# A change to a kernel

A Trainium2 kernel in Tile. Each change is traced through the code before it is run; then its result is given, and at the end why.

## The inputs

From the reference program:

~~~python
D_MODEL = 1024
BATCH = 1
SEQ = 1024
DEPTH = 1
MEM_LEN = 256
HEAD_DIM = 64
NSA_HEADS = 8
NSA_GROUPS = 2
NSA_HPG = NSA_HEADS // NSA_GROUPS
NSA_WIDTH = NSA_HEADS * HEAD_DIM
KV_WIDTH = NSA_GROUPS * HEAD_DIM
CMP_BLOCK = 32
CMP_STRIDE = 16
CMP_HIDDEN = 256
SLC_BLOCK = 64
SLC_TOPK = 16
WINDOW = 512
NSA_Q_BLOCK = 64
FORCE = 1e6
CONV_WIDTH = 512
CONV_KSIZE = 31
MEM_HEADS = 4
MEM_HEAD_DIM = 128
MEM_WIDTH = MEM_HEADS * MEM_HEAD_DIM
N_BRANCH = 3
D_FF = -(-8 * D_MODEL // (3 * 256)) * 256
IN_COLS = NSA_WIDTH + 6 * KV_WIDTH + 3 * NSA_HEADS + 2 * CONV_WIDTH + MEM_WIDTH + N_BRANCH * D_MODEL
RMS_EPS = 1e-6
LN_EPS = 1e-5
kernel_name = "nsa_conformer_memxattn_gated_hybrid"
_drawn_inputs = setup_inputs
def setup_inputs(seed: int = 0) -> dict:
    key = jax.random.key(seed)
    k = jax.random.split(key, 24)
    f32 = jnp.float32
    L = DEPTH
    def nrm(kk, shape, fan_in):
        return jax.random.normal(kk, shape, f32) * (fan_in ** -0.5)
    def gain(kk, shape):
        return 1.0 + 0.02 * jax.random.normal(kk, shape, f32)
    def small(kk, shape):
        return 0.01 * jax.random.normal(kk, shape, f32)
    return {
        "x": jax.random.normal(k[0], (BATCH, SEQ, D_MODEL), f32),
        "mem": jax.random.normal(k[1], (BATCH, MEM_LEN, D_MODEL), f32),
        "norm_mix": gain(k[2], (L, D_MODEL)),
        "w_in": nrm(k[3], (L, D_MODEL, IN_COLS), D_MODEL),
        "nsa_qk_norm": gain(k[4], (L, 4, HEAD_DIM)),
        "cmp_pos": 2.0 * small(k[5], (L, 2, CMP_BLOCK, HEAD_DIM)),
        "cmp_w1": nrm(k[6], (L, 2, CMP_BLOCK * HEAD_DIM, CMP_HIDDEN), CMP_BLOCK * HEAD_DIM),
        "cmp_w2": nrm(k[7], (L, 2, CMP_HIDDEN, HEAD_DIM), CMP_HIDDEN),
        "w_nsa_out": nrm(k[8], (L, NSA_WIDTH, D_MODEL), NSA_WIDTH),
        "conv_w": nrm(k[9], (L, CONV_KSIZE, 1, CONV_WIDTH), CONV_KSIZE),
        "conv_b": small(k[10], (L, CONV_WIDTH)),
        "conv_ln_g": gain(k[11], (L, CONV_WIDTH)),
        "conv_ln_b": small(k[12], (L, CONV_WIDTH)),
        "w_conv_out": nrm(k[13], (L, CONV_WIDTH, D_MODEL), CONV_WIDTH),
        "norm_mem": gain(k[14], (L, D_MODEL)),
        "w_mem_kv": nrm(k[15], (L, D_MODEL, 2 * MEM_WIDTH), D_MODEL),
        "mem_qk_norm": gain(k[16], (L, 2, MEM_HEAD_DIM)),
        "w_mem_out": nrm(k[17], (L, MEM_WIDTH, D_MODEL), MEM_WIDTH),
        "w_out": nrm(k[18], (L, D_MODEL, D_MODEL), D_MODEL),
        "norm_ffn": gain(k[19], (L, D_MODEL)),
        "w_gate": nrm(k[20], (L, D_MODEL, D_FF), D_MODEL),
        "w_up": nrm(k[21], (L, D_MODEL, D_FF), D_MODEL),
        "w_down": nrm(k[22], (L, D_FF, D_MODEL), D_FF),
    }
def setup_inputs(seed=0):
    import zlib
    import numpy as np
    out = dict(_drawn_inputs(seed))
    spreads = {}
    factors = {'norm_mix': 6.408,
     'nsa_qk_norm': 8.0,
     'cmp_pos': 31.723,
     'conv_b': 39.999,
     'conv_ln_g': 32.906,
     'conv_ln_b': 182.206,
     'norm_mem': 8.0,
     'mem_qk_norm': 8.0,
     'norm_ffn': 14.336}
    for name, (base, spread) in spreads.items():
        noise = np.random.default_rng([zlib.crc32(name.encode()), seed]).standard_normal(out[name].shape)
        drawn = base * np.exp(spread * noise) if base else spread * noise
        out[name] = __import__('jax').numpy.asarray(drawn.astype(out[name].dtype))
    for name, factor in factors.items():
        out[name] = (out[name] * factor).astype(out[name].dtype)
    return out
~~~

## The kernel

This version passes the check below. Parts that the changes do not touch are left out, as marked.

~~~python
from contextlib import ExitStack
import concourse.bass as bass
import concourse.tile as tile
from concourse import mybir
from concourse.masks import make_identity
from concourse._compat import with_exitstack
F32 = mybir.dt.float32
F32R = mybir.dt.float32r
BF16 = mybir.dt.bfloat16
AF = mybir.ActivationFunctionType
OP = mybir.AluOpType
AX = mybir.AxisListType
PSUM = bass.MemoryType.PSUM
DRAM = bass.MemoryType.DRAM
P = 128
S = 1024
D = 1024
NT = S // P
KT = D // P
FF = 2816
MEM = 256
NEG = -1.0e30
BIG = 3.0e38
RMS_EPS = 1e-6
LN_EPS = 1e-5
C_Q, C_KC, C_VC, C_KV, C_G, C_A, C_AG, C_QM, C_GM = 0, 512, 640, 768, 1280, 1304, 1816, 2328, 2840
TAPS = 31
FILL, TAP = 2000000, 1000000
ORDER = mybir.DependencyInfo(mybir.DependencyClass.NoSync, mybir.DependencyReason.DATA)
N_EARLY = 12
WB, LAG, SPREAD = 6, 4, 97
TAP_LEAD = 12
N_MAIN, N_W, N_F = 16, 3, 2
@with_exitstack
def hybrid_layer_kernel(
    ctx: ExitStack, tc, x, mem, norm_mix, w_in, nsa_qk_norm, cmp_pos, cmp_w1, cmp_w2, w_nsa_out,
    conv_w, conv_b, conv_ln_g, conv_ln_b, w_conv_out, norm_mem, w_mem_kv, mem_qk_norm, w_mem_out,
    w_out, norm_ffn, w_gate, w_up, w_down, out,
):
    nc = tc.nc
    x, mem, out = x[0], mem[0], out[0]
    w_in, w_mem_kv, w_out = w_in[0], w_mem_kv[0], w_out[0]
    w_gate, w_up, w_down = w_gate[0], w_up[0], w_down[0]
    cp = ctx.enter_context(tc.tile_pool(name="consts", bufs=1))
    slabs = ctx.enter_context(tc.tile_pool(name="slabs", bufs=N_MAIN))
    wsp = ctx.enter_context(tc.tile_pool(name="wsp", bufs=N_W))
    wfp = ctx.enter_context(tc.tile_pool(name="wfp", bufs=N_F))
    stage = ctx.enter_context(tc.tile_pool(name="stage", bufs=2))
    t4p = ctx.enter_context(tc.tile_pool(name="t4p", bufs=4))
    t2p = ctx.enter_context(tc.tile_pool(name="t2p", bufs=6))
    fstp = ctx.enter_context(tc.tile_pool(name="fstp", bufs=1))
    fzp = ctx.enter_context(tc.tile_pool(name="fzp", bufs=2))
    smp = ctx.enter_context(tc.tile_pool(name="smp", bufs=12))
    cnt = [3, 3, 1]
    psp = [ctx.enter_context(tc.tile_pool(name=f"psp{i}", bufs=c, space=PSUM)) for i, c in enumerate(cnt)]
    pfp = ctx.enter_context(tc.tile_pool(name="pfp", bufs=8 - sum(cnt), space=PSUM))
    drp = ctx.enter_context(tc.tile_pool(name="drp", bufs=1, space=DRAM))
    count = [0]
    def nm(s):
        count[0] += 1
        return f"{s}_{count[0]}"
    def slab(shape, dt=F32R):
        return slabs.tile([P] + shape, dt, tag="slab", name=nm("slab"))
    def wslab(shape, dt=F32R):
        return wsp.tile([P] + shape, dt, tag="wsl", name=nm("wsl"))
    def fslab(shape, dt=F32R):
        return wfp.tile([P] + shape, dt, tag="fsl", name=nm("fsl"))
    turn = [0, 0, 0]
    def anyslab(shape, dt=F32R):
        turn[0] += 1
        return (fslab if turn[0] % 5 in (2, 4) else wslab)(shape, dt)
    def t4(shape, dt=F32):
        return t4p.tile([P] + shape, dt, tag="t4", name=nm("t4"))
    def t2(shape, dt=F32, p=P):
        return t2p.tile([p] + shape, dt, tag="t2", name=nm("t2"))
    def small(n):
        if n > 8:
            return smp.tile([P, n], F32, tag="smw", name=nm("smw"), bufs=3)
        return smp.tile([P, n], F32, tag="sm", name=nm("sm"))
    order = [i for j in range(max(cnt)) for i, c in enumerate(cnt) if j < c]
    def bank(shape, dt=F32, p=P, at=None):
        if at is None:
            turn[1] += 1
            at = order[turn[1] % len(order)]
        return psp[at].tile([p] + shape, dt, tag=f"ps{at}", name=nm("ps"))
    def fbank(shape, dt=F32, p=P):
        return pfp.tile([p] + shape, dt, tag="pf", name=nm("pf"))
    def anybank(shape, dt=F32, p=P):
        turn[2] += 1
        j = turn[2] % 8
        return fbank(shape, dt, p) if j == 7 else bank(shape, dt, p, order[j])
    def const(shape, dt, name, p=P):
        return cp.tile([p] + shape, dt, tag=name, name=name)
    class low:
        def __init__(self, by):
            self.by = by
        def __enter__(self):
            self.was = tc.cur_priority
            tc.cur_priority = self.was + self.by
        def __exit__(self, *a):
            tc.cur_priority = self.was
    def sub(eng, o, a, b):
        eng.tensor_tensor(o, a, b, op=OP.subtract)
    def split(hi, lo, src, eng=None):
        m = nc.scalar.copy(hi, src)
        return m, (eng or nc.vector).tensor_tensor(lo, src, hi.bitcast(F32), op=OP.subtract)
    roots = []
    def recip_rms(ss, n, eps, w):
        r = small(w)
        roots.append(nc.scalar.activation(r, ss, AF.Sqrt, scale=1.0 / n, bias=eps).ins)
        q = small(w)
        nc.vector.reciprocal(q, r)
        return q
    products = []
    def mm(o, a, b, start, stop):
        m = nc.tensor.matmul(o, a, b, start=start, stop=stop)
        n = 1
        for d in o.shape[1:]:
            n *= d
        products.append((m.ins, n if a.dtype == F32R else 4 * n))
        return m
    def mm3(o, ah, al, bh, bl, start, stop):
        first = mm(o, ah, bh, start, False)
        mm(o, ah, bl, False, False)
        mm(o, al, bh, False, stop)
        return first
    warm = small(1)
    nc.vector.memset(warm, 1.0)
    nc.scalar.activation(warm, warm, AF.Sqrt)
# ... lines 130 to 140 left out
    nc.gpsimd.affine_select(strip[:, 640:], strip[:, 640:], pattern=[[-1, P]], base=0, channel_multiplier=1,
                            compare_op=OP.is_ge, fill=NEG)
    cmask = const([NT, 64], BF16, "cmask")
    nc.gpsimd.memset(cmask, 0.0)
    nc.gpsimd.affine_select(cmask, cmask, pattern=[[P, NT], [-16, 64]], base=-31, channel_multiplier=1,
                            compare_op=OP.is_ge, fill=NEG)
    rowok = const([1], F32, "rowok")
    nc.gpsimd.memset(rowok, 1.0)
    nc.gpsimd.affine_select(rowok, rowok, pattern=[[0, 1]], base=-31, channel_multiplier=1,
                            compare_op=OP.is_ge, fill=0.0)
# ... lines 151 to 159 left out
    vcmp = const([2, P], F32R, "vcmp")
    zd = drp.tile([3, KT, P, S], F32, tag="zd", name="zd")
    ud = drp.tile([4, P, S], F32, tag="ud", name="ud")
    od = drp.tile([4, P, S], F32, tag="od", name="od")
    md = drp.tile([4, P, S], F32, tag="md", name="md")
    qraw = drp.tile([2, NT, P, 512], F32, tag="qraw", name="qraw")
    gcol = const([2 * KT], F32, "gcol")
    def follow(m, i, why):
        tc.add_manual_dep(m.ins, i.name, ORDER, reason=why)
    his = []
    def norm_row(v, after=None):
        ss = small(1)
        m = nc.scalar.activation(t2([D], BF16), v, AF.Square, accum_out=ss)
        if after is not None:
            follow(m, after, "squares between casts")
        r = recip_rms(ss, D, RMS_EPS, 1)
        nc.vector.tensor_scalar(v, v, r, None, op0=OP.mult)
    def turn_pair(src, g0, dests, after=None):
        for kp in range(4):
            b = turned_pair([src[:, tt, :] for tt in range(2)], kp, after)
            hi, lo = dests(kp)
            for kk in range(2):
                g = gcol[:, g0 + 2 * kp + kk:g0 + 2 * kp + kk + 1]
                his.append(nc.scalar.activation(hi[:, kk], b[:, kk], AF.Copy, scale=g).ins)
                nc.vector.scalar_tensor_tensor(lo[:, kk], b[:, kk], g, hi[:, kk].bitcast(F32), op0=OP.mult,
                                               op1=OP.subtract)
    def turned_pair(js, kp, after=None):
        b = bank([2, 256])
        for kk in range(2):
            k = 2 * kp + kk
            for tt in range(2):
                m = nc.tensor.transpose(b[:, kk, tt * P:(tt + 1) * P], js[tt][:, k * P:(k + 1) * P], ident)
                if after is not None:
                    follow(m, after, "tiles by turns with products")
        return b
    XN = [[None] * 4 for _ in range(2)]
    def xn(hl, k, half, a=0, b=512):
        return XN[half][k // 2][:, hl, k % 2, a:b]
    def rows2(src, r0):
        xs = slab([2, D], F32)
        for tt in range(2):
            nc.sync.dma_start(xs[:, tt, :], src[r0 + tt * P:r0 + (tt + 1) * P, :])
        return xs
    def rows_x(tp):
        for tt in range(2):
            norm_row(xin[tp][:, tt, :], his[-1] if tp else None)
    def turn_x(tp):
        half, q = tp // 2, tp % 2
        if q == 0:
            for kp in range(4):
                XN[half][kp] = slab([2, 2, 512])
        turn_pair(xin[tp], 0, lambda kp: tuple(XN[half][kp][:, hl, :, q * 256:(q + 1) * 256] for hl in range(2)),
                  products[-1][0] if tp else None)
    def unit(src, shape, alloc=wslab, eng=None, load=False):
        if alloc is fslab:
            st = fstp.tile([P] + shape, F32, tag="fst", name=nm("fst"))
        else:
            st = stage.tile([P] + shape, F32, tag="st", name=nm("st"))
        ld = nc.sync.dma_start(st, src)
        w = alloc([2] + shape)
        split(w[:, 0], w[:, 1], st, eng)
        return (w, ld.ins) if load else w
    def col_unit(w, c0, n=P, alloc=wslab, eng=None, load=False):
        return unit(w[:, c0:c0 + n].rearrange("(k p) c -> p k c", p=P), [w.shape[0] // P, n], alloc, eng,
                    load)
    def row_units(w, c0, alloc=wslab, eng=None):
        return [unit(w[u * 512:(u + 1) * 512, c0:c0 + 256].rearrange("(k p) c -> p k c", p=P), [4, 256], alloc, eng)
                for u in range(2)]
    def chan_proj(w, half, act=xn, n=P, alloc=bank):
        o = alloc([512])
        for k in range(KT):
            mm3(o[:n], w[:, 0, k, :], w[:, 1, k, :], act(0, k, half), act(1, k, half), k == 0, k == KT - 1)
        return o
    def tok_proj(ws, tp, act=xn, alloc=bank, between=None):
        o = alloc([2, 256])
        for tt in range(2):
            if tt == 1 and between is not None:
                between()
            t = 2 * tp + tt
            half, a = t // 4, (t % 4) * P
            for k in range(KT):
                w = ws[k // 4]
                mm3(o[:, tt, :], act(0, k, half, a, a + P), act(1, k, half, a, a + P), w[:, 0, k % 4, :],
                    w[:, 1, k % 4, :], k == 0, k == KT - 1)
        return o
    def wide_unit(w, c0, u, alloc=wslab):
        st = stage.tile([P, 2, 512], F32, tag="st", name=nm("st"))
        nc.sync.dma_start(st, wide_rows(w, c0, u))
        if alloc is t4:
            w_ = (t4([2, 512], F32R), t4([2, 512], F32R))
        else:
            w_ = alloc([2, 2, 512])
            w_ = (w_[:, 0], w_[:, 1])
        split(w_[0], w_[1], st)
        return w_
    def wide_rows(w, c0, u):
        return w[u * 256:(u + 1) * 256, c0:c0 + 512].rearrange("(k p) c -> p k c", p=P)
# ... lines 257 to 270 left out
    def queries(ws, t, j, stat):
        h = stat.shape[2]
        ps = wide_proj(ws, t)
        raw, sq = t2([512]), t2([h, 512 // h])
        m = nc.scalar.copy(raw, ps)
        if j == 0:
            follow(m, roots[-1], "behind the next rows' roots")
        nc.sync.dma_start(qraw[j, t], raw)
        nc.scalar.activation(sq, ps.rearrange("p (h d) -> p h d", h=h), AF.Square)
        nc.vector.tensor_reduce(stat[:, t, :], sq, axis=AX.X, op=OP.add)
    def stat_rms(stat):
        nc.scalar.activation(stat, stat, AF.Sqrt, scale=stat.shape[2] / 512.0, bias=RMS_EPS)
        nc.vector.reciprocal(stat, stat)
    def heads_norm(v, qn):
        a, h, d = v.shape[1:]
        sq = t2([a, h, d])
        nc.scalar.activation(sq, v, AF.Square)
        ss = small(a * h)
        nc.vector.tensor_reduce(ss, sq.rearrange("p a h d -> p (a h) d"), axis=AX.X, op=OP.add)
        r = recip_rms(ss, d, RMS_EPS, a * h)
        rb = r.rearrange("p (a h) -> p a h", a=a)[:, :, :, None].to_broadcast([P, a, h, d])
        nc.vector.tensor_tensor(qn, v, rb, op=OP.mult)
    def gain_mul(t, g):
        a, h, d = t.shape[1:]
        nc.vector.tensor_tensor(t, t, g[:, None, None, :].to_broadcast([P, a, h, d]), op=OP.mult)
# ... lines 296 to 344 left out
    def tap(ct, s):
        u, acc = U[ct][:, 0], U[ct][:, 1]
        if s == 0:
            return nc.vector.tensor_scalar(acc, u, cw[:, ct, 30:31], cw[:, ct, 31:32], op0=OP.mult, op1=OP.add)
        return nc.vector.scalar_tensor_tensor(acc[:, s:], u[:, :S - s], cw[:, ct, 30 - s:31 - s], acc[:, s:],
                                              op0=OP.mult, op1=OP.add)
# ... lines 351 to 363 left out
    st = stage.tile([P, KT, 24], F32, tag="st", name=nm("st"))
# ... lines 365 to 382 left out
    def compress_in(kind, c0):
# ... lines 384 to 393 left out
        AB = slab([2, 8, 2, 64], F32)
        A, B = AB[:, 0], AB[:, 1]
# ... lines 396 to 401 left out
    def compress(kind, A, B):
# ... lines 403 to 413 left out
        return hT
    def compress_out(kind, hT, after=None):
        o = bank([64])
        for j in range(2):
# ... lines 418 to 433 left out
        nc.scalar.copy(vcmp[64:], vcmp[:64].bitcast(F32))
    def turn_keys(cat, after):
        b = bank([P], F32R)
        follow(nc.tensor.transpose(b, cat.rearrange("p a d -> p (a d)"), identr), after, "turned behind products")
        nc.vector.tensor_copy(klast[:, :, 0:64], b.rearrange("p (g c) -> p g c", g=2).bitcast(F32))
# ... lines 439 to 446 left out
    MN = [slab([2, 4, 256]) for _ in range(2)]
    turn_pair(xs, KT, lambda kp: tuple(MN[kp // 2][:, hl, 2 * (kp % 2):2 * (kp % 2) + 2, :] for hl in range(2)))
    def mn(hl, k, half, a, b):
        return MN[k // 4][:, hl, k % 4, a:b]
    KM = slab([2, 4, 256])
    VM = slab([2, 2, 512])
    for hp in range(2):
# ... lines 454 to 465 left out
    for hp in range(2):
# ... lines 467 to 469 left out
    def mem_qT(hp, tp):
# ... lines 471 to 480 left out
        QM = t4([2, 2, 256], F32R)
        split(QM[:, 0], QM[:, 1], b)
        return QM
    def mem_softmax(hp, tp, QM):
        pm = t4([2, 2, 256])
        mx, nb, den, rec = small(4), small(4), small(4), small(4)
# ... lines 487 to 495 left out
        for tt in range(2):
            for h in range(2):
                j = 2 * tt + h
                nc.scalar.activation(pm[:, tt, h, :], bs[tt][:, h, :], AF.Exp, scale=msc, bias=nb[:, j:j + 1],
                                     accum_out=den[:, j:j + 1])
        nc.vector.reciprocal(rec, den)
        for tt in range(2):
            for h in range(2):
                j = 2 * tt + h
                nc.gpsimd.tensor_scalar(pm[:, tt, h, :], pm[:, tt, h, :], rec[:, j:j + 1], 1.0,
                                        op0=OP.mult, op1=OP.mult)
        return pm
    def mem_out(hp, tp, pm, after=None):
        pts = []
        for mb in range(2):
            b = bank([2, 256])
            for h in range(2):
                for tt in range(2):
                    m = nc.tensor.transpose(b[:, h, tt * P:(tt + 1) * P], pm[:, tt, h, mb * P:(mb + 1) * P], ident)
                    if after is not None:
                        follow(m, after, "last tiles behind the next products")
            ph, pl = t2([2, 256], F32R), t2([2, 256], F32R)
            split(ph, pl, b)
            pts.append((ph, pl))
        o = bank([2, 256])
        for h in range(2):
            hh = 2 * hp + h
# ... lines 523 to 529 left out
    def mem_attention(hp, ws):
        QM, pm = {0: mem_qT(hp, 0)}, {}
        for tp in range(5):
            if tp < 3:
                QM[tp + 1] = mem_qT(hp, tp + 1)
            if tp < 4:
                pm[tp] = mem_softmax(hp, tp, QM[tp])
                queries(ws, 4 * hp + tp, 1, rqn)
            if 0 < tp < 4 or tp == 4 and hp == 0:
                mem_out(hp, tp - 1, pm[tp - 1])
        return pm[3]
    ws = [wide_unit(w_in, C_Q, u, alloc=slab if u == 3 else wslab) for u in range(4)]
    mem_attention(0, ws)
    pm3 = mem_attention(1, ws)
    stat_rms(rqn)
    KSW = [slab([2, S]) for _ in range(2)]
    nc.vector.tensor_copy(KSW[0][:, :, 0:64], klast[:, :, 0:64].bitcast(F32))
    def key_cols(s, t):
        if s == 1:
            return KSW[1][:, :, t * P:(t + 1) * P]
        return klast if t == NT - 1 else KSW[0][:, :, 64 + t * P:64 + (t + 1) * P]
    VSW = [slab([NT, 2, P]) for _ in range(2)]
    ws = [wide_unit(w_in, C_KV, u, alloc=t4 if u == 3 else wslab) for u in range(4)]
    def keys(t, cat):
        b = bank([2, 2, P], F32R)
        for j in range(4):
            nc.tensor.transpose(b[:, j // 2, j % 2, :], cat[:, j].rearrange("p a d -> p (a d)"), identr)
        for s in range(2):
            nc.vector.tensor_copy(key_cols(s, t), b[:, s].bitcast(F32))
    last = None
    for t in range(NT):
        v = wide_proj(ws, t).rearrange("p (s a g d) -> p s a g d", s=2, a=2, g=2)
        if t == 0:
            mem_out(1, 3, pm3, products[-1][0])
        kn = t2([2, 2, 64])
        heads_norm(v[:, :, 0], kn)
        nc.vector.tensor_tensor(kn, kn, gn[:, 2:4, None, :].to_broadcast([P, 2, 2, 64]), op=OP.mult)
        cat = t2([4, 2, 64], F32R)
        split(cat[:, :, 0, :], cat[:, :, 1, :], kn.rearrange("p s g d -> p (s g) d"))
        for s in range(2):
            split(VSW[s][:, t, :, 0:64], VSW[s][:, t, :, 64:128], v[:, s, 1])
        if last is not None:
            keys(t - 1, last)
        last = cat
    keys(NT - 1, last)
    with low(TAP):
        along = products[first_tap:]
        total, run, j = sum(n for _, n in along), 0, 0
        for m, n in along:
            while j < len(taps) and run * (len(taps) + TAP_LEAD) >= j * total:
                tc.add_manual_dep(tap(*taps[j]).ins, m.name, ORDER, reason="taps along the projections")
                j += 1
            run += n
    for ct in range(4):
        nc.sync.dma_start(ud[ct], U[ct][:, 1])
    def balanced(n):
        return [n] if n <= 4 else [n - n // 2, n // 2]
    def softmax_tail(i, g, br, h0, den, tiles):
        n = len(tiles)
        rec = small(n)
        nc.vector.reciprocal(rec, den)
        if br == 0 and i == 0:
            nc.vector.tensor_scalar(rec, rec, rowok, None, op0=OP.mult)
        for h in range(n):
            c0 = (4 * g + h0 + h) * 3 + br
            nc.gpsimd.tensor_scalar(tiles[h], tiles[h], rec[:, h:h + 1], gsb[:, i, c0:c0 + 1], op0=OP.mult, op1=OP.mult)
    QS, OB, QN, PC, anchors = {}, {}, {}, {}, []
    def load_q(i):
        QN[i] = t2([8, 64])
        nc.sync.dma_start(QN[i].rearrange("p h d -> p (h d)"), qraw[1, i])
        nc.vector.tensor_tensor(QN[i], QN[i], rqn[:, i, :, None].to_broadcast([P, 8, 64]), op=OP.mult)
    def chunks(i, br):
        if br == 2:
            k0, out = max(0, i - 4), []
            for n in balanced(i + 1 - k0):
                out.append((KSW[1], k0 * P, 0, n))
                k0 += n
            return out
        front = i + 1 if i < 3 else (2 if i < 5 else 3)
        out, at = [(KSW[0], 0, 64, front)], front
        while at < min(i + 1, NT - 1):
            n = min(i + 1, NT - 1) - at
            out.append((KSW[0], 64 + at * P, 0, n))
            at += n
        if i == NT - 1:
            out.append((klast, 0, 0, 1))
        return out
    def scores(i, g, br, hp):
        if br == 1 and hp == 0:
            if g == 0 and i + 1 < NT:
                load_q(i + 1)
            qd = t2([4, 2, 64])
            nc.gpsimd.tensor_tensor(qd, QN[i][:, 4 * g:4 * g + 4, None, :].to_broadcast([P, 4, 2, 64]),
                                    gn[:, 0, None, None, :].to_broadcast([P, 4, 2, 64]), op=OP.mult)
            b = bank([4, P], at=1)
            for h in range(4):
                nc.tensor.transpose(b[:, h, :], qd[:, h].rearrange("p a d -> p (a d)"), ident)
            QT = stage.tile([P, 2, 4, P], F32R, tag="st", name=nm("qt"))
            split(QT[:, 0], QT[:, 1], b)
            QS[(i, g)] = QT
            pc = t2([4, 64])
            PC[(i, g)] = [pc[:, h, :] for h in range(4)]
        QT, short = QS[(i, g)], PC[(i, g)]
        nb = i + 1 - (0 if br == 1 else max(0, i - 4))
        turn[0] += 1
        pt = (wslab if turn[0] % 5 < 3 else slab)([2, S], F32)
        tiles = [pt[:, h, :nb * P] for h in range(2)]
        mn_, den = small(8), small(4)
        parts = chunks(i, br)
        for h in range(2):
            hh = 2 * hp + h
            o, last = 0, None
            for ci, (K, c0, lead, n) in enumerate(parts):
                w = lead + n * P
                b = bank([512], at=0)[:, :w]
                mm(b, QT[:, 0, hh, :], K[:, g, c0:c0 + w], True, False)
                mm(b, QT[:, 1, hh, :], K[:, g, c0:c0 + w], False, True)
                if lead:
                    a_ = mn_[:, 6 + h:7 + h]
                    nc.vector.tensor_tensor_reduce(short[hh], b[:, :lead], cmask[:, i, :], op0=OP.add, op1=OP.min,
                                                   scale=-0.125, scalar=BIG, accum_out=a_)
                    nc.scalar.activation(short[hh], short[hh], AF.Exp, scale=-1.0, bias=a_,
                                         accum_out=den[:, 2 + h:3 + h])
                if ci == len(parts) - 1:
                    m = strip[:, 768 - n * P:]
                elif br == 2:
                    m = strip[:, :n * P]
                else:
                    m = strip[:, P:(n + 1) * P]
                acc = mn_[:, 3 * h + ci:3 * h + ci + 1]
                nc.vector.tensor_tensor_reduce(tiles[h][:, o:o + n * P], b[:, lead:], m, op0=OP.add, op1=OP.min,
                                               scale=-0.125, scalar=BIG if last is None else last, accum_out=acc)
                last = acc
                o += n * P
            nc.scalar.activation(tiles[h], tiles[h], AF.Exp, scale=-1.0, bias=last, accum_out=den[:, h:h + 1])
        if br == 1:
            softmax_tail(i, g, 0, 2 * hp, den[:, 2:4], short[2 * hp:2 * hp + 2])
        softmax_tail(i, g, br, 2 * hp, den[:, 0:2], tiles)
        return tiles
    def values(u, tiles):
        i, g, br, hp = u
        if br == 0:
            OB[0] = bank([4, P], at=2)
        o = OB[0]
        if br == 0:
            b = bank([4, P], at=1)
            for h in range(4):
                nc.tensor.transpose(b[:64, h, :], tiles[h], ident)
            pt = t2([4, P], F32R)
            split(pt[:64], pt[64:], b[:64])
            m = mm(o.rearrange("p h q -> p (h q)"), vcmp[:, g, :], pt.rearrange("p h q -> p (h q)"), True, False)
            anchors.append((3, m.ins))
            return
        V = VSW[br - 1]
        k0 = 0 if br == 1 else max(0, i - 4)
        nb = i + 1 - k0
        oh = o[:, 2 * hp:2 * hp + 2, :].rearrange("p h q -> p (h q)")
        for j0 in range(0, nb, 2):
            js = range(j0, min(j0 + 2, nb))
            b = bank([2, 2, P], at=1)
            pt = t4([2, 2, 2 * P], F32R)
            for j in js:
                for h in range(2):
                    nc.tensor.transpose(b[:, j - j0, h, :], tiles[h][:, j * P:(j + 1) * P], ident)
            n = len(js)
            bv = b.rearrange("p j h q -> p j (h q)")
            split(pt[:, 0, :n], pt[:, 1, :n], bv[:, :n])
            for j in js:
                for hl in range(2):
                    m = mm(oh, V[:, k0 + j, g, :], pt[:, hl, j - j0, :], False,
                           br == 2 and hp == 1 and j == nb - 1 and hl == 1)
        anchors.append((WB + nb, m.ins))
        if br == 2 and hp == 1:
            bot = t2([2, 2, P], p=64)
            nc.scalar.copy(bot, o[64:128].rearrange("p (a b) q -> p a b q", b=2))
            oT = t2([2, P])
            for par in range(2):
                nc.vector.tensor_tensor(oT[par * 64:(par + 1) * 64],
                                        o[0:64].rearrange("p (a b) q -> p a b q", b=2)[:, :, par, :],
                                        bot[:, :, par, :], op=OP.add)
            nc.sync.dma_start(od[2 * g:2 * g + 2, :, i * P:(i + 1) * P].rearrange("h p t -> p h t"), oT)
    load_q(0)
    ahead = []
    for i in range(NT):
        for g in range(2):
            for br, hp in ((1, 0), (1, 1), (2, 0), (2, 1)):
                if len(ahead) >= LAG:
                    for u_ in ahead.pop(0):
                        values(*u_)
                now = [((i, g, br, hp), scores(i, g, br, hp))]
                if (br, hp) == (1, 0):
                    now.insert(0, ((i, g, 0, 0), PC[(i, g)]))
                ahead.append(now)
    for us_ in ahead:
        for u_ in us_:
            values(*u_)
    late = (3 * KT - N_EARLY) * 2 * KT
    total = sum(w_ for w_, _ in anchors)
    spread, run = [], 0
    for w_, ins in anchors:
        run += w_
        while len(spread) < min(late, late * run * 100 // (total * SPREAD)):
            spread.append(ins)
    with low(FILL):
        for n_ in range(3 * KT):
            b_, d_ = n_ // KT, n_ % KT
            w = col_unit(w_in, C_GM + b_ * D + d_ * P, alloc=fslab,
                         eng=nc.vector if n_ < N_EARLY else nc.gpsimd)
            for h_ in range(2):
                ps = fbank([512])
                for k in range(KT):
                    first = mm3(ps, w[:, 0, k, :], w[:, 1, k, :], xn(0, k, h_), xn(1, k, h_), k == 0, k == KT - 1)
                    j = ((n_ - N_EARLY) * 2 + h_) * KT + k
                    if j >= 0:
                        tc.add_manual_dep(first.ins, spread[j].name, ORDER, reason="spread over the attention")
                z = fzp.tile([P, 512], F32, tag="fz", name=nm("fz"))
                nc.scalar.copy(z, ps)
                nc.sync.dma_start(zd[b_, d_, :, h_ * 512:(h_ + 1) * 512], z)
    def layer_norm(units):
        U = [slab([2, S], F32) for _ in range(4)]
        for ct in range(4):
            nc.sync.dma_start(U[ct][:, 1], ud[ct])
        def sum4(part):
            for a, b_ in ((0, 1), (2, 3), (0, 2)):
                i0 = U[a][:, part] if (a, b_) != (0, 2) else U[0][:, 0]
                i1 = U[b_][:, part] if (a, b_) != (0, 2) else U[2][:, 0]
                nc.vector.tensor_tensor(U[a][:, 0], i0, i1, op=OP.add)
                yield
        halves = [slice(half * 512, (half + 1) * 512) for half in range(2)]
        yield from sum4(1)
        for c in halves:
            pm_ = anybank([512])
            mm(pm_, ones, U[0][:, 0, c], True, True)
            for ct in range(4):
                nc.vector.tensor_tensor(U[ct][:, 1, c], U[ct][:, 1, c], pm_, op=OP.subtract)
# ... lines 765 to 769 left out
        for c in halves:
            pv = anybank([512])
            mm(pv, ones, U[0][:, 0, c], True, True)
            rs = t2([512])
            nc.scalar.activation(rs, pv, AF.Sqrt, scale=1.0, bias=LN_EPS)
            nc.vector.reciprocal(rs, rs)
            yield
            for ct in range(4):
                nc.vector.tensor_tensor(U[ct][:, 1, c], U[ct][:, 1, c], rs, op=OP.mult)
                if ct % 2:
                    yield
        for ct in range(4):
            nc.scalar.activation(U[ct][:, 0], U[ct][:, 1], AF.Silu, scale=cw[:, ct, 32:33], bias=cw[:, ct, 33:34])
            w = slab([2, S])
            split(w[:, 0], w[:, 1], U[ct][:, 0])
            units.append(w)
            yield
    acc = [slab([2, S], F32) for _ in range(4)]
    MG = [[None] * 4 for _ in range(2)]
    branches = ((2, w_mem_out), (0, w_nsa_out), (1, w_conv_out))
    nxt, conv = [unit(md[k], [S], alloc=slab) for k in range(4)], []
    steps = layer_norm(conv)
    for n_, (br, wt) in enumerate(branches):
        ins = nxt
        for dp in range(4):
            w = unit(wt[0, :, dp * 256:(dp + 1) * 256].rearrange("(k p) c -> p k c", p=P), [4, 256], alloc=anyslab)
            if dp == 2 and n_ == 0:
                nxt = [unit(od[k], [S], alloc=slab) for k in range(4)]
            elif n_ == 1:
                nxt = conv
            for d_ in (2 * dp, 2 * dp + 1):
                for _ in range(n_ + 1):
                    next(steps, None)
                wc = (d_ % 2) * P
                zz = t4([S])
                nc.sync.dma_start(zz, zd[br, d_])
                nc.scalar.activation(zz, zz, AF.Sigmoid)
                for half in range(2):
# ... lines 808 to 820 left out
                    if n_ == 2:
# ... lines 822 to 824 left out
                        split(m[:, 0, d_ % 2, :], m[:, 1, d_ % 2, :], a)
    def mg(hl, k, half, a, b):
        return MG[half][k // 2][:, hl, k % 2, a:b]
    hd = drp.tile([4, P, 2, D], F32, tag="hd", name="hd")
    FH = FF // P // 2
    ad = drp.tile([FF // P, P, S], F32, tag="ad", name="ad")
    ads = drp.tile([4, FH, P, 512], F32, tag="ads", name="ads")
    def emit_act(f, half, a):
        nc.sync.dma_start(ad[f][:, half * 512:(half + 1) * 512], a)
    def left_low(f, a0, a1):
        s_ = t2([512])
        sub(nc.gpsimd, s_, a0, a1)
        nc.sync.dma_start(ads[2, f], s_)
    def left_high(f, a0, a1):
        k = f - FH
        s_ = slab([4, 512], F32)
        nc.sync.dma_start(s_[:, 0], ad[k][:, 512:])
        nc.sync.dma_start(s_[:, 1], ad[k][:, :512])
        nc.gpsimd.tensor_tensor(s_[:, 0], a1, s_[:, 0], op=OP.add)
        sub(nc.gpsimd, s_[:, 1], s_[:, 0], s_[:, 1])
        sub(nc.gpsimd, s_[:, 2], a0, s_[:, 1])
        nc.sync.dma_start(ads[0, k], s_[:, 0])
        nc.sync.dma_start(ads[1, k], s_[:, 1])
        nc.sync.dma_start(ads[3, k], s_[:, 2])
    def gate_up(f):
        return [col_unit(w, f * P, alloc=anyslab) for w in (w_gate, w_up)]
    def plain(f, half, w):
        pg = chan_proj(w[0], half, alloc=anybank)
        s_ = t2([512])
        nc.scalar.activation(s_, pg, AF.Silu)
        pu = chan_proj(w[1], half, alloc=anybank)
        nc.vector.tensor_tensor(s_, pu, s_, op=OP.mult)
        emit_act(f, half, s_)
        return s_
    T = [[None] * 2 for _ in range(4)]
    raw, held, last = [None, None], [[], []], []
    def sb_fz():
        return fzp.tile([P, 2, 256], F32, tag="fz", name=nm("fz"))
    js = [[None] * 2 for _ in range(4)]
    def scale_h(t):
        ss = small(1)
        nc.vector.tensor_tensor(ss, sq2[t][:, 0:1], sq2[t][:, 1:2], op=OP.add)
        r = recip_rms(ss, D, RMS_EPS, 1)
        js[t // 2][t % 2] = t4([D])
        nc.vector.scalar_tensor_tensor(js[t // 2][t % 2], H[t // 2][:, t % 2, :], r, gff, op0=OP.mult, op1=OP.mult)
    def norm_h(tp):
# ... lines 871 to 875 left out
        at = []
        def turned(kp):
            b = turned_pair(js[tp], kp)
            at.append(split(XN[half][kp][:, 0, :, c], XN[half][kp][:, 1, :, c], b))
            return b
        def keep(n, j, v, c=c):
            if T[n][j] is None:
                T[n][j] = slab([2, 2, 512])
            two = split(T[n][j][:, 0, :, c], T[n][j][:, 1, :, c], v)
            if last:
                for pair_ in last:
                    for m, behind in zip(two, pair_):
                        tc.add_manual_dep(m.ins, behind.ins.name, ORDER, reason="sums' parts behind the rows'")
# ... lines 889 to 915 left out
    H = [None] * 4
    gff = fstp.tile([P, D], F32, tag="fst", name="gff")
    nc.sync.dma_start(gff, norm_ffn.to_broadcast([P, D]))
    sq2 = [small(2) for _ in range(NT)]
    def out_units(c):
        return [unit(w_out[u * 256:(u + 1) * 256, c * 512:(c + 1) * 512].rearrange("(k p) c -> p k c", p=P), [2, 512],
                     alloc=anyslab) for u in range(4)]
    nxt = out_units(0)
    for c in range(2):
# ... lines 925 to 928 left out
        for t in range(NT):
            tp, tt = t // 2, t % 2
            half, a = t // 4, (t % 4) * P
            if c == 0 and tt == 0:
                H[tp] = slab([2, D], F32)
            xr = t2([512])
            nc.sync.dma_start(xr, x[t * P:(t + 1) * P, cs])
# ... lines 936 to 940 left out
            h = H[tp][:, tt, cs]
            nc.vector.tensor_tensor(h, ps, xr, op=OP.add)
            nc.scalar.activation(xr, h, AF.Square, accum_out=sq2[t][:, c:c + 1])
            if c == 1:
                if t == NT - 1:
                    w0.append(col_unit(w_up, 0, alloc=anyslab, eng=nc.gpsimd))
                scale_h(t)
                if tt == 1:
# ... lines 949 to 956 left out
    def pieces(f):
        st = []
        for w in (w_gate, w_up):
            r = stage.tile([P, 2, 4, P], F32, tag="st", name=nm("st"))
            nc.sync.dma_start(r, w[:, f * P:(f + 1) * P].rearrange("(u k p) c -> p u k c", p=P, u=2))
            st.append(r)
        g, u = st
        s12, s34 = t4([2, 4, P]), t4([2, 4, P])
        gp = nc.gpsimd
        gp.tensor_tensor(s12[:, 0], u[:, 0], u[:, 1], op=OP.add)
        sub(gp, s12[:, 1], s12[:, 0], g[:, 0])
        sub(gp, s34[:, 0], g[:, 0], u[:, 0])
        sub(gp, s34[:, 1], g[:, 1], s12[:, 1])
        if f % 2 == 0:
            A, S12, S34 = (wslab([2, 2, 4, P]) for _ in range(3))
            U = fstp.tile([P, 2, 4, P], F32R, tag="fst", name=nm("u2"))
            U = (U[:, 0], U[:, 1])
        else:
            A, S12, S34 = (al([2, 2, 4, P]) for al in (fslab, fslab, slab))
            U = tuple(fzp.tile([P, 4, P], F32R, tag="fz", name=nm("u2")) for _ in range(2))
        split(A[:, 0], A[:, 1], g)
        split(S12[:, 0], S12[:, 1], s12)
        split(U[0], U[1], u[:, 1])
        split(S34[:, 0], S34[:, 1], s34)
        return A, S12, S34, U
    def product(w, o):
        ps = anybank([512])
        for k in range(4):
            mm3(ps, w(0, k), w(1, k), o(0, k), o(1, k), k == 0, k == 3)
        return ps
    def seven(f, A, S12, S34, U):
        def wt(t, n_):
            return lambda hl, k: t[:, hl, n_, k, :]
        def xb(half, u):
            return lambda hl, k: xn(hl, 4 * u + k, half)
        def ts(n_):
            return lambda hl, k: T[n_][k // 2][:, hl, k % 2, :]
        def plus(o, a_, b_):
            nc.vector.tensor_tensor(o, a_, b_, op=OP.add)
        p1, c11, u4, c22, c21 = (t2([512]) for _ in range(5))
        nc.scalar.copy(p1, product(wt(A, 0), xb(0, 0)))
        plus(c11, product(wt(A, 1), xb(0, 1)), p1)
        nc.scalar.activation(c11, c11, AF.Silu)
        plus(p1, product(wt(S12, 1), ts(1)), p1)
        p5 = product(wt(S12, 0), ts(0))
        plus(u4, p5, p1)
        plus(u4, product(wt(S34, 1), xb(1, 1)), u4)
        nc.scalar.activation(u4, u4, AF.Silu)
        plus(p1, product(wt(S34, 0), ts(2)), p1)
        plus(c22, p5, p1)
        nc.gpsimd.tensor_tensor(u4, u4, c22, op=OP.mult)
        emit_act(f, 1, u4)
        plus(c21, product(lambda hl, k: U[hl][:, k, :], ts(3)), p1)
        nc.gpsimd.tensor_tensor(c11, c11, c21, op=OP.mult)
        emit_act(f, 0, c11)
        (left_low if f < FH else left_high)(f, c11, u4)
    w = pieces(1)
    for f in range(1, FF // P):
        nxt = pieces(f + 1) if f + 1 < FF // P else None
        seven(f, *w)
        w = nxt
    cols = [slice(0, 512), slice(512, 1024)]
    chain = [slab([2, 2, 512], F32) for _ in range((FH + 1) // 2)]
    pools = ([0, 0, 0, 2], [1, 1, 1, None])
    X, Y = [[fbank([512]) if i is None else bank([512], at=i) for i in at] for at in pools]
    H = [slab([2, D], F32) for _ in range(4)]
    def ch(k):
        return chain[k // 2][:, k % 2]
    def src2():
        turn[0] += 1
        if turn[0] % 3:
            return t4([2, 512])
        return stage.tile([P, 2, 512], F32, tag="st", name=nm("st"))
    def wq(k, kh, dh):
        f = kh * FH + k
        return w_down[f * P:(f + 1) * P, cols[dh]]
    def aq(k, th, kh):
        return ad[kh * FH + k][:, cols[th]]
    def pair(dst, left, right):
        nc.sync.dma_start(dst[:, 0], left)
        nc.sync.dma_start(dst[:, 1], right)
        return dst
    def one(src):
        r = t2([512])
        nc.sync.dma_start(r, src)
        return r
    def p1(k):
        if k in (3, 5, 7, 9):
            tp = (k - 3) // 2
            nc.sync.dma_start(H[tp], hd[tp])
        return pair(src2(), aq(k, 0, 0), wq(k, 0, 0))
    def p5(k):
        c = pair(ch(k), ads[0, k], wq(k, 0, 1))
        sub(nc.vector, c[:, 1], c[:, 1], one(wq(k, 0, 0)))
        return c
    def p6(k):
        c = ch(k)
        nc.sync.dma_start(c[:, 0], ads[1, k])
        sub(nc.vector, c[:, 1], one(wq(k, 1, 1)), c[:, 1])
        return c
    def p3(k):
        return pair(src2(), ads[3, k], wq(k, 1, 1))
    def p7(k):
        c = pair(src2(), ads[2, k], wq(k, 1, 1))
        sub(nc.vector, c[:, 1], c[:, 1], one(wq(k, 0, 1)))
        return c
    def p2(k):
        return pair(src2(), aq(k, 0, 1), wq(k, 1, 0))
    def p4(k):
        c = pair(src2(), aq(k, 1, 1), wq(k, 1, 0))
        sub(nc.vector, c[:, 1], c[:, 1], ch(k)[:, 1])
        return c
    def product(B, srcs, start, last=False):
        def operand(k):
            s_ = srcs(k)
            o = anyslab([2, 2, 512])
            split(o[:, 0], o[:, 1], s_)
            return o
        def run(k, t, o):
            r = slice(t * P, (t + 1) * P)
            ah, al, bh, bl = o[:, 0, 0, r], o[:, 1, 0, r], o[:, 0, 1], o[:, 1, 1]
            for j, (a_, b_) in enumerate(((ah, bh), (ah, bl), (al, bh))):
                nc.tensor.matmul(B[t], a_, b_, start=start and k == 0 and j == 0, stop=k == FH - 1 and j == 2,
                                 skip_group_check=True)
        n_last = 4 if last else 0
        for k in range(FH - n_last):
            o = operand(k)
            for t in range(4):
                run(k, t, o)
        if last:
            rest = [(k, operand(k)) for k in range(FH - n_last, FH)]
            for t in range(4):
                for k, o in rest:
                    run(k, t, o)
    def into(B, th, dh, final):
        for t in range(4):
            tp = 2 * (t // 2) + th
            h = H[tp][:, t % 2, cols[dh]]
            nc.vector.tensor_tensor(h, B[t], h, op=OP.add)
            if final:
                r0 = tp * 256 + t % 2 * P
                nc.sync.dma_start(out[r0:r0 + P, cols[dh]], h)
    product(X, p1, True)
    into(X, 0, 0, False)
    product(Y, p5, True)
    into(Y, 1, 1, False)
    product(X, p6, False)
    into(X, 0, 1, False)
    product(Y, p3, False)
    into(Y, 0, 1, True)
    product(X, p7, False)
    into(X, 1, 1, True)
    product(Y, p2, True)
    into(Y, 0, 0, True)
    product(X, p4, False, True)
    into(X, 1, 0, True)
_INS = ["x", "mem", "norm_mix", "w_in", "nsa_qk_norm", "cmp_pos", "cmp_w1", "cmp_w2", "w_nsa_out", "conv_w", "conv_b",
        "conv_ln_g", "conv_ln_b", "w_conv_out", "norm_mem", "w_mem_kv", "mem_qk_norm", "w_mem_out", "w_out",
        "norm_ffn", "w_gate", "w_up", "w_down"]
_OUTS = [((1, 1024, 1024), "float32")]
def kernel(**inputs):
# ... lines 1118 to 1124 left out
    for name in _INS:
        a = _np.ascontiguousarray(inputs[name])
        arrays[f"in_{name}_dram"] = a
        args.append(nc.dram_tensor(f"in_{name}_dram", a.shape, _mybir.dt.from_np(a.dtype), kind="ExternalInput").ap())
    for i, (shape, dtype) in enumerate(_OUTS):
        dt = _mybir.dt.from_np(_np.dtype(dtype))
        args.append(nc.dram_tensor(f"out_{i}_dram", shape, dt, kind="ExternalOutput").ap())
# ... lines 1132 to 1136 left out
~~~

## The check

Each version is built for the chip and then run in the instruction-level simulator with its race detector on. The run must end, and the outputs must be finite and agree with the reference within bounds. A version can fail by a data race, a semaphore race, a deadlock, NaN or inf, wrong values, a read of memory that it has not written, or a refusal by the build. The simulator fills memory that was never written with NaN and refuses most reads of bytes that still belong to an earlier tile. Tile gives a tile its slot at its first write; tiles of one tag take their slots in the order in which the code first writes them, while other ready work may be reordered; a deadlock over slots is found when the kernel is built.

## Change 1, to the kernel above

~~~diff
--- before.py
+++ after.py
@@ -51,7 +51,7 @@
     fstp = ctx.enter_context(tc.tile_pool(name="fstp", bufs=1))
     fzp = ctx.enter_context(tc.tile_pool(name="fzp", bufs=2))
     smp = ctx.enter_context(tc.tile_pool(name="smp", bufs=12))
-    cnt = [3, 3, 1]
+    cnt = [3, 2, 2]
     psp = [ctx.enter_context(tc.tile_pool(name=f"psp{i}", bufs=c, space=PSUM)) for i, c in enumerate(cnt)]
     pfp = ctx.enter_context(tc.tile_pool(name="pfp", bufs=8 - sum(cnt), space=PSUM))
     drp = ctx.enter_context(tc.tile_pool(name="drp", bufs=1, space=DRAM))
@@ -584,16 +584,12 @@
         nc.sync.dma_start(ud[ct], U[ct][:, 1])
     def balanced(n):
         return [n] if n <= 4 else [n - n // 2, n // 2]
-    def softmax_tail(i, g, br, h0, den, tiles):
-        n = len(tiles)
-        rec = small(n)
-        nc.vector.reciprocal(rec, den)
-        if br == 0 and i == 0:
-            nc.vector.tensor_scalar(rec, rec, rowok, None, op0=OP.mult)
-        for h in range(n):
+    def softmax_tail(i, g, br, h0, rec, tiles):
+        for h in range(2):
             c0 = (4 * g + h0 + h) * 3 + br
             nc.gpsimd.tensor_scalar(tiles[h], tiles[h], rec[:, h:h + 1], gsb[:, i, c0:c0 + 1], op0=OP.mult, op1=OP.mult)
-    QS, OB, QN, PC, anchors = {}, {}, {}, {}, []
+    QS, OB, QN, PC, WT, anchors, peaks, late_turns = {}, {}, {}, {}, {}, [], [], []
+    wd = drp.tile([2 * NT, 20, 32, 4, P], F32, tag="wd", name="wd")
     def load_q(i):
         QN[i] = t2([8, 64])
         nc.sync.dma_start(QN[i].rearrange("p h d -> p (h d)"), qraw[1, i])
@@ -615,7 +611,7 @@
             out.append((klast, 0, 0, 1))
         return out
     def scores(i, g, br, hp):
-        if br == 1 and hp == 0:
+        if br == 2 and hp == 0:
             if g == 0 and i + 1 < NT:
                 load_q(i + 1)
             qd = t2([4, 2, 64])
@@ -627,14 +623,19 @@
             QT = stage.tile([P, 2, 4, P], F32R, tag="st", name=nm("qt"))
             split(QT[:, 0], QT[:, 1], b)
             QS[(i, g)] = QT
+        if br == 1 and hp == 0:
             pc = t2([4, 64])
             PC[(i, g)] = [pc[:, h, :] for h in range(4)]
-        QT, short = QS[(i, g)], PC[(i, g)]
+        QT = QS[(i, g)]
         nb = i + 1 - (0 if br == 1 else max(0, i - 4))
-        turn[0] += 1
-        pt = (wslab if turn[0] % 5 < 3 else slab)([2, S], F32)
-        tiles = [pt[:, h, :nb * P] for h in range(2)]
-        mn_, den = small(8), small(4)
+        if br == 1:
+            short = PC[(i, g)]
+            pt = slab([2, S], F32)
+            tiles = [pt[:, h, :nb * P] for h in range(2)]
+        else:
+            pt = wslab([2 * S], F32)
+            tiles = [pt[:, h * nb * P:(h + 1) * nb * P] for h in range(2)]
+        mn_, den, rec = small(8), small(4), small(4)
         parts = chunks(i, br)
         for h in range(2):
             hh = 2 * hp + h
@@ -657,32 +658,77 @@
                 else:
                     m = strip[:, P:(n + 1) * P]
                 acc = mn_[:, 3 * h + ci:3 * h + ci + 1]
-                nc.vector.tensor_tensor_reduce(tiles[h][:, o:o + n * P], b[:, lead:], m, op0=OP.add, op1=OP.min,
-                                               scale=-0.125, scalar=BIG if last is None else last, accum_out=acc)
+                peaks.append(nc.vector.tensor_tensor_reduce(
+                    tiles[h][:, o:o + n * P], b[:, lead:], m, op0=OP.add, op1=OP.min, scale=-0.125,
+                    scalar=BIG if last is None else last, accum_out=acc).ins)
+                for turned in late_turns:
+                    pass
+                late_turns.clear()
                 last = acc
                 o += n * P
             nc.scalar.activation(tiles[h], tiles[h], AF.Exp, scale=-1.0, bias=last, accum_out=den[:, h:h + 1])
+        n = 4 if br == 1 else 2
+        nc.vector.reciprocal(rec[:, :n], den[:, :n])
         if br == 1:
-            softmax_tail(i, g, 0, 2 * hp, den[:, 2:4], short[2 * hp:2 * hp + 2])
-        softmax_tail(i, g, br, 2 * hp, den[:, 0:2], tiles)
+            if i == 0:
+                nc.vector.tensor_scalar(rec[:, 2:4], rec[:, 2:4], rowok, None, op0=OP.mult)
+            softmax_tail(i, g, 0, 2 * hp, rec[:, 2:4], short[2 * hp:2 * hp + 2])
+        softmax_tail(i, g, br, 2 * hp, rec[:, 0:2], tiles)
+        if br == 2:
+            turn_window(i, g, hp, nb, pt, tiles)
         return tiles
+    def turn_window(i, g, hp, nb, pt, tiles):
+        full = min(nb, 4)
+        if hp == 0:
+            WT[(i, g)] = [(wslab([16, 4, 32], F32)[:, :4 * full], 0, full)]
+            if nb > 4:
+                t5 = pt[:, 2 * nb * P:2 * nb * P + 512].rearrange("p (n h q) -> p n h q", h=4, q=32)
+                WT[(i, g)].append((t5, 4, 1))
+        both = pt[:, :2 * nb * P].rearrange("p (h n k) -> p n h k", h=2, k=32)
+        for T_, j0, n in WT[(i, g)]:
+            late_turns.append(nc.vector.transpose(T_[:, :, 2 * hp:2 * hp + 2, :], both[:, 4 * j0:4 * (j0 + n)]))
+        if hp == 1:
+            for T_, j0, n in WT[(i, g)]:
+                for a in range(4):
+                    nc.sync.dma_start(
+                        wd[2 * i + g, 4 * j0:4 * (j0 + n), :, a, :].rearrange("n k q -> k n q"),
+                        T_[32 * a:32 * a + 32].rearrange("p n h q -> p n (h q)"))
+    def window_values(i, g, part):
+        k0 = max(0, i - 4)
+        nb = i + 1 - k0
+        if part == 0:
+            OB[(i, g)] = bank([4, P], at=2)
+        o = OB[(i, g)].rearrange("p h (a q) -> p h a q", a=4)
+        pairs = list(range(0, nb, 2))
+        cut = (len(pairs) + 1) // 2
+        for j0 in (pairs[:cut] if part == 0 else pairs[cut:]):
+            n = min(2, nb - j0)
+            lo, hi = t4([2, 4, 4, 32], F32R), t4([2, 4, 4, 32], F32R)
+            nc.sync.dma_start(lo[:, :n].bitcast(F32).rearrange("p j a h q -> p j (a h q)"),
+                              wd[2 * i + g, 4 * j0:4 * (j0 + n)].rearrange("(j b) k a q -> (b k) j (a q)", b=4))
+            split(hi[:, :n], lo[:, :n], lo[:, :n].bitcast(F32))
+            for j in range(n):
+                for hl, t_ in enumerate((hi, lo)):
+                    m = mm(o, VSW[1][:, k0 + j0 + j, g, :], t_[:, j].rearrange("p a h q -> p h a q"),
+                           j0 == 0 and j == 0 and hl == 0, False)
+        if part == 0 or len(pairs) > 1:
+            anchors.append((WB + nb, m.ins))
     def values(u, tiles):
         i, g, br, hp = u
-        if br == 0:
-            OB[0] = bank([4, P], at=2)
-        o = OB[0]
+        if br == 2:
+            window_values(i, g, hp)
+            return
+        o = OB[(i, g)]
         if br == 0:
             b = bank([4, P], at=1)
             for h in range(4):
                 nc.tensor.transpose(b[:64, h, :], tiles[h], ident)
             pt = t2([4, P], F32R)
             split(pt[:64], pt[64:], b[:64])
-            m = mm(o.rearrange("p h q -> p (h q)"), vcmp[:, g, :], pt.rearrange("p h q -> p (h q)"), True, False)
+            m = mm(o.rearrange("p h q -> p (h q)"), vcmp[:, g, :], pt.rearrange("p h q -> p (h q)"), False, False)
             anchors.append((3, m.ins))
             return
-        V = VSW[br - 1]
-        k0 = 0 if br == 1 else max(0, i - 4)
-        nb = i + 1 - k0
+        nb = i + 1
         oh = o[:, 2 * hp:2 * hp + 2, :].rearrange("p h q -> p (h q)")
         for j0 in range(0, nb, 2):
             js = range(j0, min(j0 + 2, nb))
@@ -696,10 +742,10 @@
             split(pt[:, 0, :n], pt[:, 1, :n], bv[:, :n])
             for j in js:
                 for hl in range(2):
-                    m = mm(oh, V[:, k0 + j, g, :], pt[:, hl, j - j0, :], False,
-                           br == 2 and hp == 1 and j == nb - 1 and hl == 1)
+                    m = mm(oh, VSW[0][:, j, g, :], pt[:, hl, j - j0, :], False,
+                           hp == 1 and j == nb - 1 and hl == 1)
         anchors.append((WB + nb, m.ins))
-        if br == 2 and hp == 1:
+        if hp == 1:
             bot = t2([2, 2, P], p=64)
             nc.scalar.copy(bot, o[64:128].rearrange("p (a b) q -> p a b q", b=2))
             oT = t2([2, P])
@@ -712,7 +758,7 @@
     ahead = []
     for i in range(NT):
         for g in range(2):
-            for br, hp in ((1, 0), (1, 1), (2, 0), (2, 1)):
+            for br, hp in ((2, 0), (2, 1), (1, 0), (1, 1)):
                 if len(ahead) >= LAG:
                     for u_ in ahead.pop(0):
                         values(*u_)
~~~

### Trace

1. The hunks in order.
 - `cnt = [3, 2, 2]`: pool psp1 falls from 3 banks to 2, psp2 rises from 1 to 2; pfp stays at 8 - 7 = 1. `order` follows from `cnt`.
 - `softmax_tail` takes a ready `rec`; new dicts and lists; DRAM tile `wd` [16, 20, 32, 4, 128].
 - `scores`: the query transposes move to br 2; br 1 tiles take `slab`, br 2 tiles take `wslab` laid out flat; `rec` becomes a `small(4)`.
 - The peaks and late_turns lists; one reciprocal per unit; `turn_window` called for br 2.
 - New `turn_window` (VectorE transposes, DMAs into `wd`) and `window_values` (DMAs from `wd`, a split, matmuls into OB).
 - `values`: the window opens the group; br 0 no longer starts; br 1 hp 1 stops it and evacuates.
 - The loop order becomes window first, then the selected branch.

2. `order` after the first hunk. With cnt 3, 2, 2 the comprehension gives j=0: 0,1,2; j=1: 0,1,2; j=2: 0, so seven entries. `anybank` uses `order[j]` for j 0 to 6 and fbank for 7. Indices stay in range, and the eight banks are exactly filled.

3. Fixed `at=` users inside the attention. Scores use `at=0` (3 banks), transposes use `at=1` (2 banks), OB uses `at=2` (2 banks). Each score bank is read by the reduction just after its matmuls, and each transpose bank by its split. These are short-lived. OB[(i, g)] is first written by the window's hp 0 and last read at br 1 hp 1. With two slots, the third OB waits for the first one's evacuation, which is earlier in the code. This closes.

4. Is the accumulation group still opened correctly? For i=0, nb=1, pairs=[0], cut=1: part 0 issues start=True on the first hi product, and part 1 has no pairs, with its anchor skipped because len(pairs) is 1. For i=7, k0=3, nb=5, pairs=[0,2,4], cut=2: part 0 does 0 and 2, part 1 does 4. Only j0 == 0, j == 0, hl == 0 starts, and that product writes all 512 columns of 128 partitions. The Trainium skill's PSUM page says that start clears the bank's bits over the quadrants written and that later products add. Then br 0 and br 1 add without start, and stop comes at hp 1's last block. Closed by `j0 == 0 and j == 0 and hl == 0`.

5. Are the window tiles in bounds? For nb=5, the two heads fill 2*5*128 = 1280 floats of pt's 2048; `t5` takes 1280 to 1792 as [4,4,32]. WT is [16,4,32], 2048 floats, the old slab size. `both` is [P, 20, 2, 32]; slices 0:16 and 16:20 match T_[:, :, 2hp:2hp+2, :] of [P,16,2,32] and [P,4,2,32]. hp 0 and hp 1 fill all four heads before the DMAs under `if hp == 1`. Every byte is written first.

6. Does the layout survive the round trip? The VectorE page states that its transpose works on 32×32 blocks. Partition 32a+q, column 32n+k goes to partition 32a+k, column q of block n. The store puts it at wd[.., n, k, a, h*32+q]; the load takes n=(j b), so partition 32b+k, index j, then (a, h, q). The key within a 128 block is 32b+k, matching VSW's partition. The product reads "p a h q -> p h a q" and o is viewed "p h (a q)", so query 32a+q lands in its place. Closed.

7. Slots of wslab (3). For one (i, g) the first writes run pt of hp 0, WT, pt of hp 1. With t5 the first pt lives until the DMAs; those need only these three. The next pair's pt waits for them, all earlier in the code. No cycle. Slab: XN's 8, KSW's 2 and VSW's 2 make 12 long-lived, leaving 4; br 1 units pending under LAG number at most two plus the new one. Closed.

8. `rec[:, :n]`: br 1 reads den 0:4, with 2:4 written by the short Exp of each h and 0:2 by the main Exp. br 2 reads 0:2 only. `rowok` is applied to 2:4 at i == 0, as it was to the old two columns. QS is set in br 2 hp 0, which the loop now runs first. The spread list: at the last anchor run equals total, so it reaches 192; the highest j is (11*2+1)*8+7 = 191. Closed.

9. Who else names psp1 by number? In the down projection: `pools = ([0, 0, 0, 2], [1, 1, 1, None])` and `X, Y = [[fbank([512]) if i is None else bank([512], at=i) ...`. The diff leaves both lines alone. X takes three tiles of ps0 (3 slots) and one of ps2 (2 slots): fits. Y takes three tiles of ps1, which now has `bufs=2`, and one pf tile.

10. Can Y's third tile reuse a slot in time? A slot is given at the first write. Y's first writer is `product(Y, p5, True)`, with last=False, so n_last is 0. At k=0, run(0, 0) writes Y[0] and takes ps1 slot one; run(0, 1) writes Y[1] and takes slot two; run(0, 2) writes Y[2] and needs a third. A slot is released only after all of a tile's accessors. Y[0] is written again at k=1 to 10, read by `into(Y, 1, 1, False)`, and written again by the p3 and p2 products, with its last read in `into(Y, 0, 0, True)`.

11. Could reordering let Y[0] finish first? Its last products belong to p2, after p5 and p3. `into` of p5 adds B[t] into H, and the later start=True product on the same Y[0] follows as a write after that read. Even if Y[0]'s whole chain ran ahead on its own operands, TensorE starts its matmuls in program order, and run(0, 2) of p5 stands before run(1, 0). The operand pools also rotate: `anyslab` has 3 + 2 slots, and operand k=0 is read by run(0, 2) and run(0, 3), so its slot cannot be freed. With 11 operands per product and seven products, those slots run out. Y[2] waits for Y[0]'s release, which waits for products that need operands held by Y[2]'s products. That is a cycle on any schedule.

12. Weighing. The left-out bodies (mem_softmax, wide_proj, layer_norm and others) could hold further uses of banks, but the verdict does not need them. The window rewrite closes everywhere it was traced. The certain fault is three simultaneously live ps1 accumulators in two slots, unaffected by schedule, and it should be found when slots are assigned in the build. The forecast is a deadlock over PSUM slots.

Verdict before the run: it deadlocks (chance of passing: 3 in 100).

### Result

The version deadlocked.

~~~text
DeadlockException: Deadlock detected!
Tile st_2334_13690 (needed by I-13691, InstDMACopy from kernel.py::1082) is waiting for a slot of tag 'st' of pool 'stage' (bufs=2); all of that tag's slots are held by st_2322_13582, st_2328_13636.
Tile t4_2332_13672 (needed by I-13673, InstDMACopy from kernel.py::1082) is waiting for a slot of tag 't4' of pool 't4p' (bufs=4); all of that tag's slots are held by t4_2320_13564, t4_2324_13600, t4_2326_13618, t4_2330_13654.
Tile ps_2248_12915 (needed by I-13141, InstMatmult from kernel.py::1125) is waiting for a slot of tag 'ps1' of pool 'psp1' (bufs=2); all of that tag's slots are held by ps_2246_12913, ps_2247_12914.
Tile wsl_2287_13232 (needed by I-13233, InstTensorCopy from kernel.py::105) is waiting for a slot of tag 'wsl' of pool 'wsp' (bufs=3); all of that tag's slots are held by wsl_2277_13132, wsl_2279_13152, wsl_2283_13192.
Tile fsl_2291_13272 (needed by I-13273, InstTensorCopy from kernel.py::105) is waiting for a slot of tag 'fsl' of pool 'wfp' (bufs=2); all of that tag's slots are held by fsl_2281_13172, fsl_2285_13212.
Tile t2_2343_13773 (needed by I-13774, InstDMACopy from kernel.py::1087) is waiting for a slot of tag 't2' of pool 't2p' (bufs=6); all of that tag's slots are held by t2_2308_13447, t2_2310_13466, t2_2312_13485, t2_2314_13504, t2_2316_13523, t2_2318_13542.
If the tiles on a line above must be live at the same time, raise bufs= for their tag or give some of them another tag.
  line 1178, in kernel: with _tile.TileContext(nc, schedule_with_timeline_sim=True) as tc:
~~~

## Trying a fix

Steps 9 to 11 found this fault. `ps_2248_12915` waits for tag 'ps1' (bufs=2), held by `ps_2246_12913` and `ps_2247_12914`; these are Y's three accumulators from `[1, 1, 1, None]`. The idle second ps2 bank, added by `cnt = [3, 2, 2]`, must hold Y[2].

~~~diff
--- before.py
+++ after.py
@@ -1064,5 +1064,5 @@
     cols = [slice(0, 512), slice(512, 1024)]
     chain = [slab([2, 2, 512], F32) for _ in range((FH + 1) // 2)]
-    pools = ([0, 0, 0, 2], [1, 1, 1, None])
+    pools = ([0, 0, 0, 2], [1, 1, 2, None])
     X, Y = [[fbank([512]) if i is None else bank([512], at=i) for i in at] for at in pools]
     H = [slab([2, D], F32) for _ in range(4)]
~~~

X and Y then take three ps0, two ps1, two ps2 and one pf tile, exactly the eight banks of the new `cnt`. No later `bank` call asks for another, and the operand queues in the other lines of the message should drain. The new risk is nil spare banks, as before the change. A fault in the rewritten window branch could still show only in the simulator, though its layout, bounds and start flag hold when recounted. Chance of passing: 90 in 100.

The patched version passed the check.

The patched version passed. The run confirms that Y[2] on ps2 breaks the slot cycle, and that the rewritten window branch, kept whole, gives values within bounds in the simulator; the patched version was not run on a chip. The patch cures the fault for the check. It adds no order beyond its own bank choice and gives up no part of the change. The printed code shows no second place to mend.

## Why change 1 failed

The rule is Tile's: a slot is freed only after its tile's last access. Y[0] and Y[1] stay live until `into(Y, 0, 0, True)`, and an operand is not released before all four `run` calls, one of which writes Y[2]. Before the change, `cnt = [3, 3, 1]` gave ps1 three slots, so `[1, 1, 1, None]` fitted.

On a chip. The build stops while the instructions are being ordered, so no program exists and nothing reaches a chip.

The trace in hindsight. Steps 9 to 11 decided it: three ps1 accumulators against `bufs=2`, with operands pinned by Y[2]. One ground in step 11 is false as used: "TensorE starts its matmuls in program order, and run(0, 2) of p5 stands before run(1, 0)". While the build runs, Tile may reorder ready matmuls. The operands for k = 0 to 4, which fill the 3 + 2 slots of `anyslab`, close the cycle, as the same step also says. Step 7's "at most two plus the new one" is loose: with LAG 4, the three pending units and the new one include two of branch 1. The first result, a failed build, did not settle the window rewrite; the patched version keeps that rewrite and passes, which bears out steps 3 to 8 in their conclusions. The verdict rested on no left-out line.

To carry over. When the bank counts of PSUM pools are redistributed, recount every place that names a pool by number, such as `at=` lists far below, and compare its simultaneously live tiles with the new `bufs`.
